# A change to a kernel

A Trainium2 kernel in raw Bass. Each change is traced through the code before it is run; then its result is given, and at the end why.

## The inputs

From the reference program:

~~~python
D_MODEL = 1024
BATCH = 1
SEQ = 256
DEPTH = 2
N_META = 16
NORM_EPS = 1e-6
RWKV_HEADS = 8
RWKV_HEAD_DIM = 64
RWKV_WIDTH = RWKV_HEADS * RWKV_HEAD_DIM
LORA_W = 64
LORA_A = 64
LORA_G = 128
RWKV_IN = 3 * RWKV_WIDTH + LORA_W + LORA_A + LORA_G
GN_EPS = 64e-5
LRU_BLOCKS = 8
LRU_BLOCK = 64
LRU_WIDTH = LRU_BLOCKS * LRU_BLOCK
CONV_WIDTH = 4
LRU_C = 8.0
EVEN_IN = RWKV_IN + 2 * LRU_WIDTH
EVEN_MIX = RWKV_WIDTH + LRU_WIDTH
GLA_HEADS = 4
GLA_DK = 128
GLA_DV = 256
GLA_KEY_WIDTH = GLA_HEADS * GLA_DK
GLA_VAL_WIDTH = GLA_HEADS * GLA_DV
GLA_LORA = 16
GLA_TAU = 16.0
GLA_CHUNK = 64
ODD_IN = 2 * GLA_KEY_WIDTH + 2 * GLA_VAL_WIDTH + GLA_LORA
N_GROUPS = 4
EXPERTS_PER_GROUP = 8
N_EXPERTS = N_GROUPS * EXPERTS_PER_GROUP
TOP_K = 2
EXPERT_FF = 256
N_EVEN = (DEPTH + 1) // 2
N_ODD = DEPTH // 2
kernel_name = 'hybrid_rwkv7_rglru_gla_hmoe'
~~~

The reference program's inputs, by name, type and shape:

~~~text
x: float32 [1, 256, 1024]
meta: float32 [16, 1024]
e_norm: float32 [1, 1024]
e_w_in: float32 [1, 1024, 2816]
e_mu: float32 [1, 1792]
e_decay0: float32 [1, 512]
e_decay_up: float32 [1, 64, 512]
e_iclr0: float32 [1, 512]
e_iclr_up: float32 [1, 64, 512]
e_gate_up: float32 [1, 128, 512]
e_k_k: float32 [1, 512]
e_k_a: float32 [1, 512]
e_r_k: float32 [1, 512]
e_ln_g: float32 [1, 512]
e_ln_b: float32 [1, 512]
e_conv_w: float32 [1, 4, 512]
e_conv_b: float32 [1, 512]
e_lru_wa: float32 [1, 8, 64, 64]
e_lru_ba: float32 [1, 512]
e_lru_wx: float32 [1, 8, 64, 64]
e_lru_bx: float32 [1, 512]
e_lru_lambda: float32 [1, 512]
e_w_out: float32 [1, 1024, 1024]
o_norm: float32 [1, 1024]
o_w_in: float32 [1, 1024, 3088]
o_g_up: float32 [1, 16, 512]
o_g_b: float32 [1, 512]
o_head_gain: float32 [1, 1024]
o_w_out: float32 [1, 1024, 1024]
m_norm: float32 [2, 1024]
m_w_group: float32 [2, 1024, 4]
m_b_group: float32 [2, 4]
m_w_router: float32 [2, 1024, 32]
m_b_router: float32 [2, 32]
m_w_gate: float32 [2, 32, 1024, 256]
m_w_up: float32 [2, 32, 1024, 256]
m_w_down: float32 [2, 32, 256, 1024]
final_norm: float32 [1024]
~~~

## The kernel

This version passes the check below. Parts that the changes do not touch are left out, as marked.

~~~python
from contextlib import ExitStack
import concourse.bass as bass
from concourse import mybir
ALU = mybir.AluOpType
ACT = mybir.ActivationFunctionType
AXX = mybir.AxisListType.X
F32 = mybir.dt.float32
BF16 = mybir.dt.bfloat16
I32 = mybir.dt.int32
U32 = mybir.dt.uint32
P = 128
D = 1024
KD = D // P
META = 16
SEQ = 256
T = META + SEQ
L = 64
NC = 5
TP = NC * L
PAD = TP - T
EPS = 1e-6
GN_EPS = 64e-5
E_IN = 2816
O_IN = 3088
NE = 32
NG = 4
FF = 256
NPAIR = NE // 2
NIT = NPAIR // 2
SLOTS = 64
SLAB = 4 * TP
FAR = 4096.0
TILES = [(META, P), (META + P, P), (0, META)]
PV = {}
# ... lines 35 to 40 left out
NPV = _at
O_GROUPS = [(2048, 16), (0, 256), (256, 256), (512, 256), (768, 256)] + [(1024 + 256 * i, 256) for i in range(4)] \
    + [(2064 + 256 * i, 256) for i in range(4)]
O_UNITS = [1, 2, 2, 2, 2, 3, 3, 3, 3, 2, 2, 2, 2]
E_TILES = [14, 15, 16, 17, 18, 19, 20, 21, 12, 13, 4, 5, 6, 7, 0, 1, 2, 3, 8, 9, 10, 11]
def program(nc, a, out, y_dram):
    ctx = ExitStack()
    with ctx:
        def sb(name, shape, dt=F32):
            return ctx.enter_context(nc.sbuf_tensor(name, shape, dt))
        def sem(name):
            return ctx.enter_context(nc.semaphore(name))
        ps = ctx.enter_context(nc.psum_tensor("ps", [P, 8, 512], F32))
        RA = sb("RA", [P, 12288])
        W = sb("W", [P, 21 * SLAB])
        U = sb("U", [P, 8192])
# ... lines 57 to 61 left out
        before = sb("before", [P, P])
# ... lines 63 to 72 left out
        BI = sb("BI", [P, NG + NE])
# ... lines 74 to 79 left out
        tokp = sb("tokp", [P, 2, 3])
        def arr(first, *dims):
            n = 1
            for d in dims:
                n *= d
            v = W[:, first * SLAB:first * SLAB + n]
            names = " ".join("abcdef"[:len(dims)])
            return v.rearrange(f"p ({names}) -> p {names}", **{"abcdef"[i]: d for i, d in enumerate(dims)}) \
                if len(dims) > 1 else v
        block = ctx.enter_context(nc.Block())
        S = {}
        def s(name):
            if name not in S:
                S[name] = sem(name)
            return S[name]
        xtok = U[:, 0:3 * D].rearrange("p (t d) -> p t d", t=3)
        xnE = arr(19, KD, T)
        rT, kT, vT, aT, LW, CUM, EX, KK, KM = (arr(i, 4, TP) for i in (0, 1, 2, 3, 17, 18, 6, 7, 8))
        AR = arr(9, 4, NC, 2, L)
        Kt, Bt, BV, GT = (arr(i, 4, TP) for i in (11, 12, 13, 14))
        mixT = arr(15, 8, T)
        MA = arr(19, NC, 4, 2, L)
        MB = arr(17, NC, 4, 2, L)
        CT = arr(1, NC, 4, L)
        X, XT, YY = (arr(i, NC, 4, L) for i in (3, 4, 5))
        Vtk, Ktk, Btk = (arr(i, NC, 4, L) for i in (6, 7, 8))
        RH = W[:, 2 * SLAB:2 * SLAB + 256].rearrange("p (j v) -> p j v", j=4)
        nSA = W[:, 2 * SLAB + 256:2 * SLAB + 512].rearrange("p (j v) -> p j v", j=4)
        oT = arr(11, 4, TP)
        ST = W[:, 12 * SLAB:12 * SLAB + 256].rearrange("p (j v) -> p j v", j=4)
        STn = W[:, 12 * SLAB + 256:12 * SLAB + 512].rearrange("p (j v) -> p j v", j=4)
        raw = W[:, 4 * SLAB:4 * SLAB + 4 * 273].rearrange("p (s t) -> p s t", s=4)
        WA, GD, DT = (W[:, 5 * SLAB + i * T:5 * SLAB + (i + 1) * T] for i in range(3))
        rs = W[:, 6 * SLAB:6 * SLAB + T]
        xb, gb, xc, ga, gi, t1, t2, hh, aa = (arr(i, 4, T + 3 if i == 9 else T) for i in (9, 10, 11, 12, 13, 17, 18, 7, 8))
        lora = W[:, 14 * SLAB + 512:14 * SLAB + 1024]
        pvr = W[:, 14 * SLAB + 1024:14 * SLAB + 1152]
        gup = W[:, 14 * SLAB:14 * SLAB + 512]
        lruw = sb("lruw", [P, 2, 4, L])
        wring = RA[:, :].rearrange("p (s k c) -> p s k c", s=6, k=KD)
        wout = U[:, :].rearrange("p (k d) -> p k d", k=KD)
        sq = xnE
        xnO = arr(19, KD, TP)
        qO, kO = arr(0, 4, TP), arr(1, 4, TP)
        rr = arr(2, 8, T)
        Vo = arr(4, 3, D)
        rsO = W[:, 6 * SLAB + 600:6 * SLAB + 600 + T]
        LA, CU, QE, KDc, EA, QH, KH = (arr(i, 4, TP) for i in (7, 8, 9, 10, 11, 12, 13))
        EB = arr(18, 4, TP)
        PT = arr(14, 3, 4, L)
        PTt = W[:, 17 * SLAB:17 * SLAB + 768].rearrange("p (s h t) -> p s h t", s=3, h=4)
        gdT = W[0:16, 14 * SLAB + 800:14 * SLAB + 800 + T]
        kdt = arr(15, 3, 4, P)
        SG = [arr(17, 4, FF), arr(18, 4, FF)]
        oG = arr(12, 8, TP)
        sqG = arr(10, 8, T)
        elast = sb("elast", [P, 4, NC])
        gupO = sb("gupO", [16, 4 * P])
        PLACE = {1: (0, 0), 2: (0, 1), 3: (1, 0), 4: (1, 1), 0: (2, 0)}
        slot_w = [RA[:, 0:12288].rearrange("p (e w) -> p e w", e=2), W[:, 0:12288].rearrange("p (e w) -> p e w", e=2)]
        xpart = U[:, 0:3072].bitcast(BF16).rearrange("p (t x d) -> p t x d", t=2, x=3)
        xmeta = U[0:96, 3072:3584].bitcast(BF16)
        xgT = U[:, 3584:5632].rearrange("p (k t) -> p k t", k=KD)
        sil, hid = U[:, 5632:5888], U[:, 5888:6144]
        hidT = U[:, 6144:6400].rearrange("p (k t) -> p k t", k=2)
        Rb = U[:, 6400:6656].bitcast(BF16).rearrange("p (t c) -> p t c", t=2)
        Rm = U[0:96, 6656:6784].bitcast(BF16)
        tbs = U[:, 6784:6806].rearrange("p (b x) -> p b x", b=2)
        sel = U[:, 6806:6814].rearrange("p (b x) -> p b x", b=2)
        ix = U[:, 6816:6818]
        inext, icur = (U[:, i:i + 2].bitcast(U32) for i in (6820, 6822))
        wnext, wcur = U[:, 6824:6826], U[:, 6826:6828]
        yst = W[:, 12288:14336].rearrange("p (s d) -> p s d", s=2)
        rest = W[:, 14336:17408].rearrange("p (u d) -> p u d", u=6)
        AT = [slice(0, P), slice(0, P), slice(32, 32 + META)]
        yrow = W[:, 12288:18432].rearrange("p (t x d) -> p t x d", t=3, x=2)
        at = [18432]
        def rt(*dims, dt=F32):
            n = 1
            for d in dims:
                n *= d
            w = n if dt != BF16 else (n + 1) // 2
            v = W[:, at[0]:at[0] + w]
            at[0] += w
            if dt != F32:
                v = v.bitcast(dt)[:, 0:n]
            names = " ".join("abcd"[:len(dims)])
            return v.rearrange(f"p ({names}) -> p {names}", **{"abcd"[i]: d for i, d in enumerate(dims)}) \
                if len(dims) > 1 else v
        rsM = rt(T)
        LG = rt(3, NG + NE)
# ... lines 171 to 177 left out
        VV = rt(3, NPAIR, 12, dt=BF16)
        fnb = arr(0, D)
        fss = rt(2)
        assert at[0] <= 19 * SLAB
        @block.sync
        def _(sp):
# ... lines 184 to 195 left out
            def experts(y):
                p0 = sp_passes[y - 1]
                gate, up = (a[key][y].rearrange("e (p k) f -> p e (k f)", k=KD) for key in ("m_w_gate", "m_w_up"))
                down = a["m_w_down"][y].rearrange("e (p k) d -> p e (k d)", k=2)
                def pair(slot, i, it):
                    sp.wait_ge(s("gu_done"), 2 * it + slot + 1)
                    sp.dma_start(slot_w[slot][:, :, 0:2048], gate[:, bass.ds(i, 2), :]).then_inc(s(f"ld_gu{slot}"), 16)
                    sp.dma_start(slot_w[slot][:, :, 2048:4096], up[:, bass.ds(i, 2), :]).then_inc(s(f"ld_gu{slot}"), 16)
                    sp.wait_ge(s("rows_done"), 2 * it + slot + 1)
                    sp.dma_start(slot_w[slot][:, :, 4096:6144], down[:, bass.ds(i, 2), :]).then_inc(s(f"ld_d{slot}"), 16)
                first = p0 * NIT
                pair(0, 0, first)
                sp.wait_ge(s("res_add"), KD * (y + 1))
                pair(1, 2, first)
                with sp.Fori(1, NIT) as n:
                    for slot in range(2):
                        pair(slot, 4 * n + 2 * slot, n + first)
                sp.wait_ge(s("npass"), y + 1)
                passes = sp_passes[y] = sp.value_load(np_i[0:1, y:y + 1], min_val=1, max_val=5)
                with sp.If(passes > 1):
                    with sp.Fori(1, passes) as q:
                        with sp.Fori(0, NIT) as n:
                            for slot in range(2):
                                pair(slot, 4 * n + 2 * slot, (q + p0) * NIT + n)
            sp.wait_ge(s("proj_done"), 22)
            experts(0)
# ... lines 222 to 238 left out
        def _(act):
            act_passes = {-1: 0}
            n_link = [0]
            def link(ins):
                n_link[0] += 1
                ins.then_inc(s("act_chain"), 1)
                act.wait_ge(s("act_chain"), n_link[0])
# ... lines 246 to 263 left out
            def load_router(y):
                act.dma_start(wr[:, :, 0:NG], a["m_w_group"][y].rearrange("(p k) c -> p k c", k=KD)).then_inc(s("ld_wr"), 16)
                act.dma_start(wr[:, :, NG:], a["m_w_router"][y].rearrange("(p k) c -> p k c", k=KD)).then_inc(s("ld_wr"), 16)
                act.dma_start(BI[:, 0:NG], a["m_b_group"][y:y + 1, :].broadcast_to([P, NG])).then_inc(s("ld_bi"), 16)
                act.dma_start(BI[:, NG:], a["m_b_router"][y:y + 1, :].broadcast_to([P, NE])).then_inc(s("ld_bi"), 16)
# ... lines 269 to 293 left out
            def aux(u, *ins_of):
                act.wait_ge(s("aux_done"), u + 1)
                nc.scalar.activation(*ins_of[:3], **ins_of[3]).then_inc(s("aux_evac"), 1)
# ... lines 297 to 376 left out
            def norm(i, dst, scratch, after):
                for k in range(KD):
                    act.wait_ge(s(after[0]), after[1] + (k if after[0] == "res_add" else 0))
                    nc.scalar.activation(sq[:, k], hT[:, k], ACT.Square).then_inc(s("nsq"), 1)
                act.wait_ge(s("nss"), i)
                nc.scalar.activation(scratch, ps[:, 7, 0:T], ACT.Sqrt, bias=epsb[:, 0:1], scale=1.0 / D) \
                    .then_inc(s("nrs"), 1)
            def experts(y):
# ... lines 385 to 409 left out
                def gathered(it):
                    act.wait_ge(s("g_done"), it + 1)
                    for b in range(2):
                        ins = nc.scalar.activation(xgT[:, 2 * b:2 * b + 2], ps[:, b, :].rearrange("p (k t) -> p k t", k=2),
                                                   ACT.Copy)
                    ins.then_inc(s("xga"), 1)
                def tables(it):
                    act.wait_ge(s("tb_done"), it + 1)
                    nc.scalar.activation(tbs, ps[:, 5, 256:278].rearrange("p (b x) -> p b x", b=2), ACT.Copy) \
                        .then_inc(s("tb_evac"), 1)
                def step(it, more):
                    for b in range(2):
                        i = 2 * it + b
                        act.wait_ge(s("gu_done"), i + 3)
                        nc.scalar.activation(sil, ps[:, 4, 0:FF], ACT.Silu).then_inc(s("sil"), 1)
                        if b == 1 and more:
                            gathered(it + 1)
                        if b == 0 and more:
                            tables(it + 1)
                        act.wait_ge(s("ht_done"), i + 1)
                        nc.scalar.activation(hidT, ps[:, 5, 0:FF].rearrange("p (k t) -> p k t", k=2),
                                             ACT.Copy).then_inc(s("hte"), 1)
                        act.wait_ge(s("rows_done"), i + 3)
# ... lines 433 to 436 left out
                with act.Fori(0, passes) as q:
                    tables((q + p0) * NIT)
                    gathered((q + p0) * NIT)
                    with act.Fori(0, NIT - 1) as n:
                        step((q + p0) * NIT + n, True)
                    step((q + p0) * NIT + NIT - 1, False)
                act.wait_ge(s("scat"), y + 1)
                for n, (t0, cnt) in enumerate(TILES):
# ... lines 445 to 452 left out
            for n in range(29):
# ... lines 454 to 461 left out
                elif n < 21:
                    g, t = (n - 9) // 3, (n - 9) % 3
                    rows = 64 if t == 2 else P
                    args = (Vo[0:rows, t, g * 256:(g + 1) * 256], b[0:rows, 0:256], ACT.Copy)
                else:
                    args = (rr[:, n - 21], b[:, 0:T], ACT.Silu)
# ... lines 468 to 475 left out
                            .then_inc(s("gx_evac"), 1)
                    act.wait_ge(s("gx_evac"), 4)
                    link(nc.scalar.activation(EA[:, :, PAD:TP], LA[:, :, PAD:TP], ACT.Abs))
                    link(nc.scalar.activation(EA[:, :, PAD:TP], EA[:, :, PAD:TP], ACT.Exp, scale=-1.0))
                    nc.scalar.activation(EA[:, :, PAD:TP], EA[:, :, PAD:TP], ACT.Ln, bias=1.0).then_inc(s("gln"), 1)
                if n == 10:
                    act.wait_ge(s("cu_set"), 1)
                    nc.scalar.activation(EB, CU, ACT.Exp).then_inc(s("ge"), 1)
                    act.wait_ge(s("kd_in"), 1)
                    nc.scalar.activation(EA, EA, ACT.Exp).then_inc(s("ge"), 1)
                if n == 13:
                    act.wait_ge(s("kdt_done"), 1)
                    for sl in range(3):
                        rows = 64 if sl == 2 else P
                        ins = nc.scalar.activation(kdt[0:rows, sl], ps[0:rows, 4 + sl, :].rearrange("p (h k) -> p h k", h=4),
                                                   ACT.Copy)
                    ins.then_inc(s("kdt_set"), 1)
                if n >= 12 and n % 2 == 0 and n < 24:
                    i = (n - 12) // 2
                    act.wait_ge(s("lev_in"), i + 1)
                    e = (EB, EA)[i % 2]
                    nc.scalar.activation(e, e, ACT.Exp).then_inc(s("lev_e"), 1)
            for i in range(NC):
                act.wait_ge(s("og_done"), i + 1)
                nc.scalar.activation(oG[:, :, i * L:(i + 1) * L], ps[:, i % 2, :].rearrange("p (x t) -> p x t", x=8),
                                     ACT.Copy).then_inc(s("og_evac"), 1)
            act.wait_ge(s("og_evac"), NC)
            for x in range(8):
                nc.scalar.activation(sqG[:, x], oG[:, x, PAD:TP], ACT.Square).then_inc(s("og_sq"), 1)
            for h in range(4):
                act.wait_ge(s("og_ss"), h + 1)
                nc.scalar.activation(LA[:, h, 0:T], ps[:, 4 + h, 0:T], ACT.Sqrt, bias=epsb[:, 0:1], scale=1.0 / 256) \
                    .then_inc(s("og_rs"), 1)
            experts(1)
            for n in range(2):
                act.wait_ge(s("fin_h"), n + 1)
                link(nc.scalar.activation(yrow[:, n, 1, :], yrow[:, n, 0, :], ACT.Square, accum_out=fss[:, n:n + 1]))
                nc.scalar.activation(fss[:, n:n + 1], fss[:, n:n + 1], ACT.Sqrt, bias=epsb[:, 0:1], scale=1.0 / D) \
                    .then_inc(s("fin_rs"), 1)
        @block.gpsimd
        def _(pool):
            pool_passes = {-1: 0}
            n_link = [0]
            def link(ins):
                n_link[0] += 1
                ins.then_inc(s("pool_chain"), 1)
                pool.wait_ge(s("pool_chain"), n_link[0])
            def keep(dst, src, pattern, base, mult=1, op=ALU.is_ge):
                link(pool.affine_select(out=dst, in_=src, pattern=pattern, compare_op=op, fill=0.0, base=base,
                                        channel_multiplier=mult))
# ... lines 526 to 530 left out
            for h in range(2):
                r = slice(64 * h, 64 * h + 64)
                link(pool.memset(onesbd[r, r], 1.0))
                keep(id64[r, :], ones[r, 0:64], [[-1, 64]], 0, op=ALU.is_equal)
# ... lines 535 to 537 left out
            for h in range(2):
                r = slice(64 * h, 64 * h + 64)
                for lev in range(6):
                    m = 1 << lev
# ... lines 542 to 546 left out
            for b in range(2):
                pool.sem_inc(s(f"y_free{b}"), 1)
            pool.iota(iota_b[:, :], [[1, SLOTS]], base=0, channel_multiplier=0, allow_small_or_imprecise_dtypes=True)
            for i in range(8):
                pool.memset(rev[:, i:i + 1], float(8 - i))
# ... lines 552 to 556 left out
            def experts(y):
                p0 = pool_passes[y - 1]
                for n, (_, cnt) in enumerate(TILES):
                    for hf in range(2):
                        pool.wait_ge(s("part1"), 6 * y + 2 * n + hf + 1)
                        if n == 2:
                            pool.wait_ge(s("rest1"), 6 * y + 2 * n + hf)
                        c = slice(hf * 512, hf * 512 + 512)
                        one = xpart[:, n, 0, c] if n < 2 else xmeta[32:32 + META, c]
                        pool.tensor_tensor(rest[AT[n], 2 * n + hf], rest[AT[n], 2 * n + hf], one, ALU.subtract) \
                            .then_inc(s("rest1"), 1)
                pool.wait_ge(s("rest1"), 6 * y + 6)
                for n, (_, cnt) in enumerate(TILES):
                    for hf in range(2):
                        pool.wait_ge(s("part2"), 6 * y + 2 * n + hf + 1)
                        if n == 2:
                            pool.wait_ge(s("part3"), 6 * y + 2 * n + hf)
                        c = slice(hf * 512, hf * 512 + 512)
                        two = xpart[:, n, 1, c] if n < 2 else xmeta[32:32 + META, c]
                        three = xpart[:, n, 2, c] if n < 2 else xmeta[64:64 + META, c]
# ... lines 577 to 580 left out
                with pool.Fori(0, passes) as q:
                    with pool.Fori(0, NIT) as n:
                        it = (q + p0) * NIT + n
                        for b in range(2):
# ... lines 585 to 587 left out
                            pool.indirect_dma_start(out=y_dram, out_offset=bass.IndirectOffsetOnAxis(ap=icur[:, b:b + 1], axis=0),
                                                    in_=yst[:, b, :], in_offset=None,
                                                    bounds_check=last_out, oob_is_err=False).then_inc(s(f"y_st{b}"), 16)
                        for b in range(2):
                            pool.wait_ge(s(f"y_st{b}"), it * 16 + 16)
# ... lines 593 to 597 left out
        def _(pe):
# ... lines 599 to 603 left out
            for n, (t0, cnt) in enumerate(TILES):
                for k in range(KD):
                    b = 2 * n + k // 4 if n < 2 else 4
                    o = ps[:, b, (k % 4) * P:(k % 4) * P + cnt] if n < 2 else ps[:, b, k * META:(k + 1) * META]
                    ins = pe.transpose(o, xtok[0:cnt, n, k::KD], ident[0:cnt, 0:cnt])
                    if k % 4 == 3 and (n < 2 or k == 7):
                        ins.then_inc(s("h_tr"), 1)
            pe.wait_ge(s("ld_pv"), 240)
# ... lines 612 to 618 left out
            def proj(n):
                if n >= 4:
                    pe.wait_ge(s("proj_evac"), n - 3)
                if n % 2 == 0:
                    g = n // 2
                    pe.wait_ge(s(f"ld_w{g % 6}"), 16 * (g // 6 + 1))
                for k in range(KD):
                    if n == 0:
                        pe.wait_ge(s("xn0"), k + 1)
                    ins = pe.matmul(ps[:, n % 4, 0:T], wring[:, (n // 2) % 6, k, (n % 2) * P:(n % 2) * P + P],
                                    xnE[:, k], start=(k == 0), stop=(k == KD - 1))
                ins.then_inc(s("proj_done"), 1)
            def aux(u, *pairs, n=T):
                if u >= 5:
                    pe.wait_ge(s("aux_evac"), u - 3)
                for out_rows, lhs, rhs in pairs:
                    ins = pe.matmul(ps[out_rows, 4 + u % 4, 0:n], lhs, rhs, start=True, stop=True)
                ins.then_inc(s("aux_done"), 1)
            full = slice(0, P)
            for n in range(10):
                proj(n)
# ... lines 640 to 642 left out
            for g in range(2):
                for j in range(4):
                    aux(1 + 4 * g + j, *[(slice(64 * h, 64 * h + 64), lruw[64 * h:64 * h + 64, g, j],
                                          xc[64 * h:64 * h + 64, j]) for h in range(2)])
            for n in range(10, 18):
# ... lines 648 to 650 left out
            for g in range(2):
                r = slice(64 * g, 64 * g + 64)
                for j in range(4):
                    aux(9 + 4 * g + j, (full, lora[r, j * P:(j + 1) * P], WA[r, :]))
            for j in range(4):
                aux(17 + j, (full, gup[:, j * P:(j + 1) * P], GD[:, :]))
            proj(18)
            proj(19)
            pe.wait_ge(s("delta_in"), 1)
            pe.wait_ge(s("consts"), 2)
            for j in range(4):
                aux(21 + j, (full, onesbd[:, :], Bt[:, j]), n=TP)
            proj(20)
            proj(21)
            pe.wait_ge(s("delta_in"), 2)
            for j in range(4):
                aux(25 + j, (full, onesbd[:, :], KK[:, j]), n=TP)
            pe.wait_ge(s("delta_in"), 3)
            pe.wait_ge(s("aux_evac"), 29)
            for c in range(NC):
                t = slice(c * L, (c + 1) * L)
                if c >= 1:
                    pe.wait_ge(s("pm_evac"), c)
                    pe.wait_ge(s("tok_evac"), c)
                for j in range(4):
                    for h in range(2):
                        r = slice(64 * h, 64 * h + 64)
                        ar = AR[r, j, c].rearrange("p x t -> p (x t)")
                        pe.matmul(ps[r, 0, j * P:(j + 1) * P], Bt[r, j, t], ar, start=True, stop=True)
                        pe.matmul(ps[r, 1, j * P:(j + 1) * P], Kt[r, j, t], ar, start=True, stop=True)
                        pe.matmul(ps[r, 2, 256 + j * L:256 + (j + 1) * L], vT[r, j, t], id64[r, :], start=True, stop=True)
                        pe.matmul(ps[r, 3, j * L:(j + 1) * L], Kt[r, j, t], id64[r, :], start=True, stop=True)
                        ins = pe.matmul(ps[r, 3, 256 + j * L:256 + (j + 1) * L], Bt[r, j, t], id64[r, :],
                                        start=True, stop=True)
                ins.then_inc(s("pm_done"), 1)
            pe.wait_ge(s("pm_evac"), NC)
            for n in range(5 * NC):
                c = n % NC
                pe.wait_ge(s("x_set"), n + 1)
                if n >= 2:
                    pe.wait_ge(s("y_evac"), n - 1)
                for j in range(4):
                    for h in range(2):
                        r = slice(64 * h, 64 * h + 64)
                        ins = pe.matmul(ps[r, 4 + n % 2, j * L:(j + 1) * L], CT[r, c, j], X[r, c, j],
                                        start=True, stop=True)
                ins.then_inc(s("y_done"), 1)
                pe.wait_ge(s("y_evac"), n + 1)
                if n >= 2:
                    pe.wait_ge(s("z_used"), n - 1)
                for j in range(4):
                    for h in range(2):
                        r = slice(64 * h, 64 * h + 64)
                        lhs, rhs = (XT[r, c, j], YY[r, c, j]) if n < 4 * NC else (YY[r, c, j], XT[r, c, j])
                        ins = pe.matmul(ps[r, 6 + n % 2, j * L:(j + 1) * L], lhs, rhs, start=True, stop=True)
                ins.then_inc(s("z_done"), 1)
            pe.wait_ge(s("z_used"), 5 * NC)
            pe.wait_ge(s("pm_evac"), NC)
            pe.wait_ge(s("tok_evac"), NC)
            for c in range(NC):
                t = slice(c * L, (c + 1) * L)
                pe.wait_ge(s("st_set"), c + 1)
                def heads(bank, *terms, js=range(4)):
                    for j in js:
                        for i, (lhs, rhs) in enumerate(terms):
                            for h in range(2):
                                r = slice(64 * h, 64 * h + 64)
                                ins = pe.matmul(ps[r, bank, j * L:(j + 1) * L], lhs(r, j), rhs(r, j),
                                                start=(i == 0), stop=(i == len(terms) - 1))
                    return ins
                heads(0, (lambda r, j: AR[r, j, c, 0], lambda r, j: ST[r, j]),
                      (lambda r, j: MB[r, c, j, 0], lambda r, j: Vtk[r, c, j])).then_inc(s("rh_done"), 1)
                out_terms = ((lambda r, j: ST[r, j], lambda r, j: AR[r, j, c, 1]),
                             (lambda r, j: Vtk[r, c, j], lambda r, j: MB[r, c, j, 1]))
                if c >= 1:
# ... lines 726 to 743 left out
            def out_proj(y):
                pe.wait_ge(s("ld_wout"), 16 * (y + 1))
                pe.wait_ge(s("mix_ready"), y + 1)
                for m in range(KD):
                    if m >= 4:
                        pe.wait_ge(s("res_add"), KD * y + m - 3)
                    for k in range(8):
                        ins = pe.matmul(ps[:, m % 4, 0:T], wout[:, k, m::KD], mixT[:, k], start=(k == 0), stop=(k == 7))
                    ins.then_inc(s("res_done"), 1)
            def norm(i):
                for k in range(KD):
                    pe.wait_ge(s("nsq"), 8 * i + k - 7)
                    ins = pe.matmul(ps[:, 7, 0:T], ones[:, :], sq[:, k], start=(k == 0), stop=(k == KD - 1))
                ins.then_inc(s("nss"), 1)
            def experts(y):
# ... lines 759 to 762 left out
                for m in range(2):
                    for n, (t0, cnt) in enumerate(TILES):
                        half = min(64, cnt - 64 * m)
                        for k in range(KD if half > 0 else 0):
                            ins = pe.matmul(ps[64 * m:64 * m + half, 6, n * 36:n * 36 + 36],
                                            xnE[:, k, t0 + 64 * m:t0 + 64 * m + half], wr[:, k, :],
                                            start=(k == 0), stop=(k == KD - 1))
                ins.then_inc(s("lg_done"), 1)
# ... lines 771 to 776 left out
                M = META
# ... lines 778 to 842 left out
                with pe.Fori(0, passes) as q:
# ... lines 844 to 846 left out
                    with pe.Fori(0, NIT - 1) as n:
                        step((q + p0) * NIT + n, n, True)
                    step((q + p0) * NIT + NIT - 1, NIT - 1, False)
                pe.sem_inc(s("pe_end"), 1)
                if y == 0:
                    for n, (t0, cnt) in enumerate(TILES):
                        pe.wait_ge(s("y_sum"), n + 1)
                        for k in range(KD):
                            bk = 2 * n + k // 4 if n < 2 else 4
                            o = ps[:, bk, (k % 4) * P:(k % 4) * P + cnt] if n < 2 else ps[:, bk, k * META:(k + 1) * META]
                            ins = pe.transpose(o, yrow[0:cnt, n, 0, k::KD], ident[0:cnt, 0:cnt])
                            if k % 4 == 3 and (n < 2 or k == 7):
                                ins.then_inc(s("h_tr"), 1)
                else:
# ... lines 861 to 872 left out
            def decayed_rows():
                pe.wait_ge(s("kd_set"), 1)
                pe.wait_ge(s("gx_evac"), 4)
                for h in range(4):
                    for c in range(NC):
                        sl, half = PLACE[c]
                        ins = pe.matmul(ps[64 * half:64 * half + 64, 4 + sl, h * P:(h + 1) * P],
                                        KDc[:, h, c * L:(c + 1) * L], ident[:, :], start=True, stop=True)
                ins.then_inc(s("kdt_done"), 1)
            def pairs(i):
# ... lines 883 to 889 left out
                for h in range(4):
                    for c in (1, 2, 3, 4, 0):
                        sl, half = PLACE[c]
                        bk, o = (4 + 2 * (i % 2), sl * 256) if sl < 2 else (5 + 2 * (i % 2), 0)
                        ins = pe.matmul(ps[64 * half:64 * half + 64, bk, o + h * L:o + (h + 1) * L],
                                        kk[:, h, c * L:(c + 1) * L], qq[:, h, c * L:(c + 1) * L], start=True, stop=True)
                ins.then_inc(s("pt_done"), 1)
            for g, (c0, w) in enumerate(O_GROUPS):
                pe.wait_ge(s(f"ld_w{g % 6}"), 16 * (g // 6 + 1 + (2 if g % 6 < 5 else 1)))
                wg = wring[:, g % 6]
                if g == 0:
                    todo = [(slice(0, 16), T, lambda k: wg[:, k, 0:16], lambda k: xnO[:, k, PAD:TP])]
                elif 5 <= g < 9:
                    todo = [(slice(0, cnt), 256, lambda k, c=c0_, n=cnt: xnO[:, k, c:c + n], lambda k: wg[:, k, :])
                            for c0_, cnt in ((L, P), (3 * L, P), (0, L))]
                else:
                    todo = [(slice(0, P), T, lambda k, m=m: wg[:, k, m * P:(m + 1) * P], lambda k: xnO[:, k, PAD:TP])
                            for m in range(2)]
                for rows, n, lhs, rhs in todo:
                    if unit >= 4:
                        pe.wait_ge(s("oproj_evac"), unit - 3)
                    for k in range(KD):
                        ins = pe.matmul(ps[rows, unit % 4, 0:n], lhs(k), rhs(k), start=(k == 0), stop=(k == KD - 1))
                    ins.then_inc(s("oproj"), 1)
                    unit += 1
                    if unit == 14:
                        decayed_rows()
                    if unit >= 15 and unit % 2 == 1 and unit < 29:
                        pairs((unit - 15) // 2)
                if g == 4:
                    for j in range(4):
                        pe.matmul(ps[:, 4 + j, 0:T], gupO[:, j * P:(j + 1) * P], gdT, start=True, stop=True) \
                            .then_inc(s("gx"), 1)
            pe.wait_ge(s("oproj_evac"), 29)
            pe.wait_ge(s("pt_used"), 7)
            pe.wait_ge(s("kdt_set"), 1)
            def state_in(c):
                sl, half = PLACE[c]
                r = slice(64 * half, 64 * half + 64)
                for h in range(4):
                    ins = pe.matmul(ps[:, 2 + 2 * (c % 3) + h // 2, (h % 2) * 256:(h % 2) * 256 + 256], kdt[r, sl, h, :],
                                    Vo[r, sl, h * 256:(h + 1) * 256], start=True, stop=True)
                ins.then_inc(s("sg_done"), 1)
            for c in range(3):
                state_in(c)
            for c in range(NC):
                sl, half = PLACE[c]
                r = slice(64 * half, 64 * half + 64)
                pe.wait_ge(s("sg_set"), 4 * c + 1)
                if c >= 2:
                    pe.wait_ge(s("og_evac"), c - 1)
                for m in range(2):
                    for h in range(4):
                        for x in range(2):
                            o = ps[64 * m:64 * m + 64, c % 2, (2 * h + x) * L:(2 * h + x + 1) * L]
                            v0 = x * P + 64 * m
                            pe.matmul(o, SG[c % 2][:, h, v0:v0 + 64], QE[:, h, c * L:(c + 1) * L], start=True, stop=False)
                            ins = pe.matmul(o, Vo[r, sl, h * 256 + v0:h * 256 + v0 + 64], PT[r, sl, h, :],
                                            start=False, stop=True)
                ins.then_inc(s("og_done"), 1)
                if c == 1:
                    state_in(3)
            for h in range(4):
                for x in range(2):
                    pe.wait_ge(s("og_sq"), 2 * h + x + 1)
                    ins = pe.matmul(ps[:, 4 + h, 0:T], ones[:, :], sqG[:, 2 * h + x], start=(x == 0), stop=(x == 1))
                ins.then_inc(s("og_ss"), 1)
            out_proj(1)
            experts(1)
        @block.vector
        def _(v):
            v_passes = {-1: 0}
            n_link = [0]
            def link(ins):
                n_link[0] += 1
                ins.then_inc(s("dve_chain"), 1)
                v.wait_ge(s("dve_chain"), n_link[0])
            def col(name, j):
                return pv[:, PV[name] + j:PV[name] + j + 1]
            tt = v.tensor_tensor
            stt = v.scalar_tensor_tensor
            v.memset(epsb[:, 0:1], EPS)
            v.memset(epsb[:, 1:2], GN_EPS).then_inc(s("eps_set"), 1)
            for i in range(5):
                v.wait_ge(s("h_tr"), i + 1)
                if i < 4:
# ... lines 976 to 992 left out
            for k in range(KD):
                stt(out=xnE[:, k], in0=hT[:, k], scalar=gains[:, 0, k:k + 1], in1=rs, op0=ALU.mult, op1=ALU.mult) \
                    .then_inc(s("xn0"), 1)
            v.wait_ge(s("xn0"), KD)
# ... lines 997 to 1015 left out
            link(v.tensor_scalar(slam[:, 2], slam[:, 2], 0.0, None, ALU.max))
            link(stt(out=slam[:, 5], in0=slam[:, 5], scalar=2.0, in1=slam[:, 2], op0=ALU.mult, op1=ALU.add))
            v.tensor_scalar(slam[:, 5], slam[:, 5], -8.0, None, ALU.mult).then_inc(s("slam_set"), 1)
            v.wait_ge(s("proj_evac"), 4)
            for j in range(4):
                cw = [pv[:, PV["conv_w"] + 4 * i + j:PV["conv_w"] + 4 * i + j + 1] for i in range(4)]
                link(v.tensor_scalar(xc[:, j], xb[:, j, 3:T + 3], cw[3], col("conv_b", j), ALU.mult, ALU.add))
                for i in range(3):
                    link(stt(out=xc[:, j], in0=xb[:, j, i:i + T], scalar=cw[i], in1=xc[:, j], op0=ALU.mult, op1=ALU.add))
            v.sem_inc(s("conv"), 1)
            v.wait_ge(s("proj_evac"), 8)
# ... lines 1027 to 1029 left out
            def shift(i, dst, m):
                v.wait_ge(s("proj_evac"), 9 + i)
                q = raw[:, i % 4]
                link(tt(DT, q[:, 0:T], q[:, 1:T + 1], ALU.subtract))
                stt(out=dst, in0=DT, scalar=col("mu", m), in1=q[:, 1:T + 1], op0=ALU.mult, op1=ALU.add) \
                    .then_inc(s("shifted"), 1)
                v.wait_ge(s("shifted"), i + 1)
# ... lines 1037 to 1040 left out
            link(tt(xb[:, :, 0:T], aa, aa, ALU.mult))
            stt(out=t1, in0=xb[:, :, 0:T], scalar=1.0, in1=t1, op0=ALU.add, op1=ALU.mult).then_inc(s("lru_in"), 1)
            shift(3, kT[:, 1, PAD:TP], 5)
            v.wait_ge(s("lru_a"), 9)
# ... lines 1045 to 1058 left out
            link(last)
            tt(Bt, KK, KK, ALU.mult).then_inc(s("delta_in"), 1)
            v.wait_ge(s("aux_evac"), 17)
            link(v.tensor_scalar(LW, EX, -0.6065306597126334, None, ALU.mult))
# ... lines 1063 to 1066 left out
            def ch(x):
                return x.rearrange("p j (c t) -> p (j c) t", t=L)
# ... lines 1069 to 1074 left out
            v.wait_ge(s("exps"), 1)
            tt(ar[:, :, 0], ch(KK), ch(EX), ALU.mult).then_inc(s("ex_used"), 1)
            for j in range(4):
                last = v.tensor_scalar(KM[:, j], aT[:, j], col("k_a", j), omka[:, j:j + 1], ALU.mult, ALU.add)
# ... lines 1079 to 1083 left out
            v.tensor_copy(dlast[:, :, :], EX.rearrange("p j (c t) -> p j c t", t=L)[:, :, :, L - 1])
            tt(ar[:, :, 1], ch(rT), ch(EX), ALU.mult).then_inc(s("ex_used"), 1)
            shift(13, vT[:, 3, PAD:TP], 11)
            for j in range(4):
# ... lines 1088 to 1090 left out
            tt(Kt, KM, EX, ALU.mult)
            tt(Bt, Bt, EX, ALU.mult).then_inc(s("delta_in"), 1)
            v.wait_ge(s("aux_evac"), 29)
            link(tt(BV, BV, vT, ALU.mult))
            def over(m, n):
                return m[:, None, :].to_broadcast([P, n, m.shape[-1]]) if len(m.shape) == 2 else None
# ... lines 1097 to 1106 left out
            def wide(m):
                return m.unsqueeze(1).to_broadcast([P, 4 * NC, L])
# ... lines 1109 to 1111 left out
            def couple(lev, c):
                return tt(CT[:, c], MA[:, c, :, 0], m_lev[:, lev].unsqueeze(1).to_broadcast([P, 4, L]), ALU.mult)
# ... lines 1114 to 1159 left out
            def res_add(y):
                for m in range(KD):
                    v.wait_ge(s("res_done"), KD * y + m + 1)
                    tt(hT[:, m], hT[:, m], ps[:, m % 4, 0:T], ALU.add).then_inc(s("res_add"), 1)
                v.wait_ge(s("res_add"), KD * (y + 1))
            def norm(i, gain, scratch, dst):
                v.wait_ge(s("nrs"), i)
                link(v.reciprocal(scratch, scratch))
                for k in range(KD):
                    stt(out=dst[:, k], in0=hT[:, k], scalar=gains[:, gain, k:k + 1], in1=scratch,
                        op0=ALU.mult, op1=ALU.mult).then_inc(s("xn"), 1)
            def wide3(x, n):
                return x.unsqueeze(2).to_broadcast([P, 3, n])
            def first_max(dst, src, top, n, tmp):
                link(tt(tmp, src, wide3(top, n), ALU.is_equal))
                link(tt(tmp, tmp, rev[:, 8 - n:].unsqueeze(1).to_broadcast([P, 3, n]), ALU.mult))
                link(v.tensor_reduce(gsum, tmp, AXX, ALU.max))
                link(tt(dst, tmp, wide3(gsum, n), ALU.is_equal))
            def experts(y):
# ... lines 1179 to 1243 left out
                def onehot(n):
                    for t in range(2):
                        tt(Rb[:, t].rearrange("p (e c) -> p e c", e=4), iota_b[:, :].unsqueeze(1).to_broadcast([P, 4, SLOTS]),
                           RM[:, t, bass.ds(4 * n, 4)].unsqueeze(2).to_broadcast([P, 4, SLOTS]), ALU.is_equal)
                    tt(Rm.rearrange("p (e c) -> p e c", e=4), iota_b[0:96, :].unsqueeze(1).to_broadcast([96, 4, SLOTS]),
                       RMx[0:96, bass.ds(4 * n, 4)].unsqueeze(2).to_broadcast([96, 4, SLOTS]), ALU.is_equal) \
                        .then_inc(s("R_set"), 1)
                def gathered(it):
                    v.wait_ge(s("g_done"), it + 1)
                    for b in range(2):
                        ins = v.tensor_copy(xgT[:, 4 + 2 * b:6 + 2 * b], ps[:, 2 + b, :].rearrange("p (k t) -> p k t", k=2))
                    ins.then_inc(s("xgd"), 1)
                def tables(it):
# ... lines 1257 to 1261 left out
                    v.wait_ge(s("tbl"), it * 6 + 1)
                    stt(out=ix, in0=tbs[:, :, 2], scalar=-FAR, in1=ix, op0=ALU.mult, op1=ALU.add).then_inc(s("tbl"), 1)
                    v.wait_ge(s("tbl"), it * 6 + 2)
                    stt(out=ix, in0=sel[:, :, 0], scalar=float(T), in1=ix, op0=ALU.mult, op1=ALU.add).then_inc(s("tbl"), 1)
                    v.tensor_reduce(wnext, sel[:, :, 1:4], AXX, ALU.add)
                    v.wait_ge(s("tbl"), it * 6 + 3)
# ... lines 1268 to 1270 left out
                def step(it, n, more):
# ... lines 1272 to 1282 left out
                    for b in range(2):
                        i = 2 * it + b
                        v.wait_ge(s("sil"), i + 1)
                        tt(hid, sil, ps[:, 4, FF:2 * FF], ALU.mult).then_inc(s("hid"), 1)
                        if b == 1 and more:
                            gathered(it + 1)
# ... lines 1289 to 1304 left out
                for n, (t0, cnt) in enumerate(TILES):
                    if y == 1 and n == 2:
                        v.wait_ge(s(f"ld_y{n}"), 32 * (y + 1))
                        continue
# ... lines 1309 to 1342 left out
            v.wait_ge(s("ge"), 1)
            v.tensor_copy(elast[:, :, :], EB.rearrange("p j (c t) -> p j c t", t=L)[:, :, :, L - 1])
            link(tt(QE, qO, EB, ALU.mult))
            v.wait_ge(s("ge"), 2)
            tt(KDc, kO, EA, ALU.mult).then_inc(s("kd_set"), 1)
            v.wait_ge(s("kd_set"), 1)
            def halves(x, m):
                return flat(x).rearrange("p (b x r) -> p b x r", x=2, r=m)
            def level_in(i):
                m = L >> (i + 1)
                nb = SLAB // (2 * m)
                e, c = halves((EB, EA)[i % 2], m), halves(CU, m)
                ref = c[:, :, 0, m - 1:m].to_broadcast([P, nb, m])
                tt(e[:, :, 0], ref, c[:, :, 0], ALU.subtract)
                tt(e[:, :, 1], c[:, :, 1], ref, ALU.subtract).then_inc(s("lev_in"), 1)
            def pt_add(i):
                v.wait_ge(s("pt_done"), i + 1)
                mask = id64[:, :] if i == 0 else m_lev[:, 6 - i]
                for rows, sl, bk, n in ((slice(0, P), slice(0, 2), 4 + 2 * (i % 2), 8),
                                        (slice(0, 64), slice(2, 3), 5 + 2 * (i % 2), 4)):
                    dst = (PT if i == 0 else PTt)[rows, sl].rearrange("p s h t -> p (s h) t")
                    mk = mask[rows].unsqueeze(1).to_broadcast([rows.stop, n, L])
                    ins = tt(dst, ps[rows, bk, 0:n * L].rearrange("p (x t) -> p x t", t=L), mk, ALU.mult)
                ins.then_inc(s("pt_used"), 1)
                v.wait_ge(s("pt_used"), i + 1)
                if i:
                    tt(PT[:, 0:2], PT[:, 0:2], PTt[:, 0:2], ALU.add)
                    link(tt(PT[0:64, 2], PT[0:64, 2], PTt[0:64, 2], ALU.add))
            level_in(0)
            for i in range(6):
                m = L >> (i + 1)
                if i < 5:
                    level_in(i + 1)
                v.wait_ge(s("lev_e"), i + 1)
                if i >= 1:
                    v.wait_ge(s("pt_done"), i + 1)
                e = halves((EB, EA)[i % 2], m)
                tt(halves(KH, m)[:, :, 0], halves(kO, m)[:, :, 0], e[:, :, 0], ALU.mult)
                tt(halves(QH, m)[:, :, 1], halves(qO, m)[:, :, 1], e[:, :, 1], ALU.mult).then_inc(s("qk_set"), 1)
                v.wait_ge(s("qk_set"), i + 1)
                pt_add(i)
            pt_add(6)
            v.memset(SG[0], 0.0).then_inc(s("sg_set"), 1)
            for c in range(NC - 1):
                v.wait_ge(s("sg_done"), c + 1)
                if c >= 1:
                    v.wait_ge(s("og_done"), c)
                v.wait_ge(s("sg_set"), 4 * c + 1)
                for h in range(4):
                    stt(out=SG[(c + 1) % 2][:, h], in0=SG[c % 2][:, h], scalar=elast[:, h, c:c + 1],
                        in1=ps[:, 2 + 2 * (c % 3) + h // 2, (h % 2) * 256:(h % 2) * 256 + 256], op0=ALU.mult, op1=ALU.add) \
                        .then_inc(s("sg_set"), 1)
            v.wait_ge(s("oproj_evac"), 29)
            for x in range(8):
                ins = v.tensor_scalar(rr[:, x], rr[:, x], col("gain", x), None, ALU.mult)
            link(ins)
            for h in range(4):
                v.wait_ge(s("og_rs"), h + 1)
                link(v.reciprocal(LA[:, h, 0:T], LA[:, h, 0:T]))
                for x in range(2):
                    link(tt(rr[:, 2 * h + x], rr[:, 2 * h + x], LA[:, h, 0:T], ALU.mult))
                    ins = tt(mixT[:, 2 * h + x], oG[:, 2 * h + x, PAD:TP], rr[:, 2 * h + x], ALU.mult)
            ins.then_inc(s("mix_ready"), 1)
            res_add(1)
            experts(1)
            v.wait_ge(s("ld_fn"), 16)
            v.wait_ge(s("y_sum"), 5)
            for n in range(2):
                v.wait_ge(s("hr_done"), n + 1)
                rows = yrow[:, n, 0].rearrange("p (d k) -> p k d", k=KD)
                for hf in range(2):
                    ins = tt(rows[:, 4 * hf:4 * hf + 4], rows[:, 4 * hf:4 * hf + 4],
                             ps[:, 2 * n + hf, :].rearrange("p (k d) -> p k d", k=4), ALU.add)
                ins.then_inc(s("fin_h"), 1)
            for n in range(2):
                v.wait_ge(s("fin_rs"), n + 1)
                link(v.reciprocal(fss[:, n:n + 1], fss[:, n:n + 1]))
                stt(out=yrow[:, n, 0], in0=yrow[:, n, 0], scalar=fss[:, n:n + 1], in1=fnb, op0=ALU.mult, op1=ALU.mult) \
                    .then_inc(s("out_set"), 1)
_INS = ['x', 'meta', 'e_norm', 'e_w_in', 'e_mu', 'e_decay0', 'e_decay_up', 'e_iclr0', 'e_iclr_up', 'e_gate_up', 'e_k_k',
# ... lines 1423 to 1425 left out
def kernel(**inputs):
    import numpy as _np
    import concourse.bacc as _bacc
    from concourse.bass_utils import run_bass_kernel_spmd as _run
    nc = _bacc.Bacc("TRN2", target_bir_lowering=False, num_devices=1)
    arrays, args = {}, {}
    for name in _INS:
        x = _np.ascontiguousarray(inputs[name])
        arrays[f"in_{name}_dram"] = x
        args[name] = nc.dram_tensor(f"in_{name}_dram", x.shape, mybir.dt.from_np(x.dtype), kind="ExternalInput").ap()
    out = nc.dram_tensor("out_0_dram", (1, SEQ, D), F32, kind="ExternalOutput").ap()
    y_rows = nc.dram_tensor("y_rows", (2 * T, D), F32).ap()
# ... lines 1438 to 1441 left out
~~~

## The check

Each version is built for the chip and then run in the instruction-level simulator with its race detector on. The run must end, and the outputs must be finite and agree with the reference within bounds. A version can fail by a data race, a semaphore race, a deadlock, NaN or inf, wrong values, a read of memory that it has not written, or a refusal by the build. The simulator fills memory that was never written with NaN and refuses most reads of bytes that still belong to an earlier tile.

## Change 1, to the kernel above

~~~diff
--- before.py
+++ after.py
@@ -497,7 +497,7 @@
                     nc.scalar.activation(e, e, ACT.Exp).then_inc(s("lev_e"), 1)
             for i in range(NC):
                 act.wait_ge(s("og_done"), i + 1)
-                nc.scalar.activation(oG[:, :, i * L:(i + 1) * L], ps[:, i % 2, :].rearrange("p (x t) -> p x t", x=8),
+                nc.scalar.activation(oG[:, :, i * L:(i + 1) * L], ps[:, i, :].rearrange("p (x t) -> p x t", x=8),
                                      ACT.Copy).then_inc(s("og_evac"), 1)
             act.wait_ge(s("og_evac"), NC)
             for x in range(8):
@@ -672,19 +672,24 @@
                 if c >= 1:
                     pe.wait_ge(s("pm_evac"), c)
                     pe.wait_ge(s("tok_evac"), c)
+                HALF = (slice(0, 64), slice(64, P))
                 for j in range(4):
-                    for h in range(2):
-                        r = slice(64 * h, 64 * h + 64)
-                        ar = AR[r, j, c].rearrange("p x t -> p (x t)")
-                        pe.matmul(ps[r, 0, j * P:(j + 1) * P], Bt[r, j, t], ar, start=True, stop=True)
-                        pe.matmul(ps[r, 1, j * P:(j + 1) * P], Kt[r, j, t], ar, start=True, stop=True)
+                    for r in HALF:
+                        pe.matmul(ps[r, 0, j * P:(j + 1) * P], Bt[r, j, t], AR[r, j, c].rearrange("p x t -> p (x t)"),
+                                  start=True, stop=True)
+                    for r in HALF:
+                        pe.matmul(ps[r, 1, j * P:(j + 1) * P], Kt[r, j, t], AR[r, j, c].rearrange("p x t -> p (x t)"),
+                                  start=True, stop=True)
+                    for r in HALF:
                         pe.matmul(ps[r, 2, 256 + j * L:256 + (j + 1) * L], vT[r, j, t], id64[r, :], start=True, stop=True)
+                    for r in HALF:
                         pe.matmul(ps[r, 3, j * L:(j + 1) * L], Kt[r, j, t], id64[r, :], start=True, stop=True)
+                    for r in HALF:
                         ins = pe.matmul(ps[r, 3, 256 + j * L:256 + (j + 1) * L], Bt[r, j, t], id64[r, :],
                                         start=True, stop=True)
                 ins.then_inc(s("pm_done"), 1)
             pe.wait_ge(s("pm_evac"), NC)
-            for n in range(5 * NC):
+            def couple_x(n):
                 c = n % NC
                 pe.wait_ge(s("x_set"), n + 1)
                 if n >= 2:
@@ -695,6 +700,11 @@
                         ins = pe.matmul(ps[r, 4 + n % 2, j * L:(j + 1) * L], CT[r, c, j], X[r, c, j],
                                         start=True, stop=True)
                 ins.then_inc(s("y_done"), 1)
+            couple_x(0)
+            for n in range(5 * NC):
+                c = n % NC
+                if n + 1 < 5 * NC:
+                    couple_x(n + 1)
                 pe.wait_ge(s("y_evac"), n + 1)
                 if n >= 2:
                     pe.wait_ge(s("z_used"), n - 1)
@@ -923,32 +933,37 @@
             pe.wait_ge(s("oproj_evac"), 29)
             pe.wait_ge(s("pt_used"), 7)
             pe.wait_ge(s("kdt_set"), 1)
-            def state_in(c):
+            for u in range(2 * (NC - 1)):
+                c, pair = u // 2, u % 2
                 sl, half = PLACE[c]
                 r = slice(64 * half, 64 * half + 64)
-                for h in range(4):
-                    ins = pe.matmul(ps[:, 2 + 2 * (c % 3) + h // 2, (h % 2) * 256:(h % 2) * 256 + 256], kdt[r, sl, h, :],
+                if u >= 3:
+                    pe.wait_ge(s("sg_set"), 2 * (u - 3) + 3)
+                for h in (2 * pair, 2 * pair + 1):
+                    ins = pe.matmul(ps[:, 5 + u % 3, (h % 2) * 256:(h % 2) * 256 + 256], kdt[r, sl, h, :],
                                     Vo[r, sl, h * 256:(h + 1) * 256], start=True, stop=True)
                 ins.then_inc(s("sg_done"), 1)
-            for c in range(3):
-                state_in(c)
+                if u == 2:
+                    for cs in ((1, 2), (3, 4), (0,)):
+                        for h in range(4):
+                            for x in range(2):
+                                for m in range(2):
+                                    for d in cs:
+                                        sd, hd = PLACE[d]
+                                        rd = slice(64 * hd, 64 * hd + 64)
+                                        v0 = h * 256 + x * P + 64 * m
+                                        pe.matmul(ps[64 * m:64 * m + 64, d, (2 * h + x) * L:(2 * h + x + 1) * L],
+                                                  Vo[rd, sd, v0:v0 + 64], PT[rd, sd, h, :],
+                                                  start=(h == 0 and x == 0), stop=False)
             for c in range(NC):
-                sl, half = PLACE[c]
-                r = slice(64 * half, 64 * half + 64)
                 pe.wait_ge(s("sg_set"), 4 * c + 1)
-                if c >= 2:
-                    pe.wait_ge(s("og_evac"), c - 1)
-                for m in range(2):
-                    for h in range(4):
-                        for x in range(2):
-                            o = ps[64 * m:64 * m + 64, c % 2, (2 * h + x) * L:(2 * h + x + 1) * L]
+                for h in range(4):
+                    for x in range(2):
+                        for m in range(2):
                             v0 = x * P + 64 * m
-                            pe.matmul(o, SG[c % 2][:, h, v0:v0 + 64], QE[:, h, c * L:(c + 1) * L], start=True, stop=False)
-                            ins = pe.matmul(o, Vo[r, sl, h * 256 + v0:h * 256 + v0 + 64], PT[r, sl, h, :],
-                                            start=False, stop=True)
+                            ins = pe.matmul(ps[64 * m:64 * m + 64, c, (2 * h + x) * L:(2 * h + x + 1) * L],
+                                            SG[c % 2][:, h, v0:v0 + 64], QE[:, h, c * L:(c + 1) * L], start=False, stop=True)
                 ins.then_inc(s("og_done"), 1)
-                if c == 1:
-                    state_in(3)
             for h in range(4):
                 for x in range(2):
                     pe.wait_ge(s("og_sq"), 2 * h + x + 1)
@@ -1384,13 +1399,13 @@
             pt_add(6)
             v.memset(SG[0], 0.0).then_inc(s("sg_set"), 1)
             for c in range(NC - 1):
-                v.wait_ge(s("sg_done"), c + 1)
                 if c >= 1:
                     v.wait_ge(s("og_done"), c)
                 v.wait_ge(s("sg_set"), 4 * c + 1)
                 for h in range(4):
+                    v.wait_ge(s("sg_done"), 2 * c + h // 2 + 1)
                     stt(out=SG[(c + 1) % 2][:, h], in0=SG[c % 2][:, h], scalar=elast[:, h, c:c + 1],
-                        in1=ps[:, 2 + 2 * (c % 3) + h // 2, (h % 2) * 256:(h % 2) * 256 + 256], op0=ALU.mult, op1=ALU.add) \
+                        in1=ps[:, 5 + (2 * c + h // 2) % 3, (h % 2) * 256:(h % 2) * 256 + 256], op0=ALU.mult, op1=ALU.add) \
                         .then_inc(s("sg_set"), 1)
             v.wait_ge(s("oproj_evac"), 29)
             for x in range(8):
~~~

### Trace

1. The hunks in order.
   - ACT evacuation: the source bank changes from `i % 2` to `i`, destination `oG`, semaphores `og_done`/`og_evac`.
   - PE chunk products: the two halves are issued side by side per product; banks 0 to 3, `pm_done`.
   - PE inverse loop: `couple_x(n)` is split out and called one trip ahead; banks 4+n%2 and 6+n%2, semaphores `x_set`, `y_evac`, `y_done`, `z_used`.
   - PE state terms: eight units u in banks 5+u%3, with `sg_set` and `sg_done`. The local Vo·PT terms move to u == 2 in banks 0 to 4.
   - PE output loop: only the SG·QE terms remain, accumulating into bank c. The `og_evac` wait is gone.
   - DVE state loop: `sg_done` is waited on per pair, and the bank index follows the new layout. The `og_done` wait stays.

2. ACT evacuation. Chunk i goes to bank i, i = 0..4, and PE's last write is `ps[64 * m:64 * m + 64, c, ...]` followed by `og_done`. Trip 0 reads bank 0 after `og_done` 1, trip 2 bank 2 after 3, trip 4 bank 4 after 5. Are all 512 columns written? (2h+x)·64 for h 0..3 and x 0..1 covers 0 to 511, and m covers both partition halves. Producer and reader match.

3. Chunk products. For j=0 the new order is bank 0 rows 0-63, bank 0 rows 64-127, bank 1 twice, bank 2 twice, then bank 3 in two column ranges. The outputs are the same set as before. Could two row tiles collide in one bank? The operands on rows r write PSUM partitions r, so the pair uses different column tiles and different quadrants. The Trainium skill's PSUM page places the measured collision of two TensorE row tiles in one bank × quadrant; these pairs never share a quadrant. The last matmul of the trip still carries `pm_done`, and matmuls complete in program order. No fault here.

4. Inverse loop. `couple_x(0)` waits for `x_set` 1. Trip 0 calls `couple_x(1)`, which waits for `x_set` 2 and writes bank 5, then waits for `y_evac` 1 and writes bank 6. Trip 1 calls `couple_x(2)`: `x_set` 3, `y_evac` 1, bank 4 again, whose y(0) has been evacuated. Trip 23 calls `couple_x(24)`; trip 24 calls none. Y banks are guarded by `y_evac` n-1 and Z banks by `z_used` n-1. Can `x_set` n+2 depend on z(n)? A chunk recurs every 5 trips, so the data needs only z(n-4). The order in which DVE issues `x_set` and `z_used` lies in left-out lines, so this stays open and is not guessed at.

5. Accumulation bits in banks 0 to 4. At u == 2, for each (d, m), `start=(h == 0 and x == 0)` fires once, on the first matmul into that bank and half. It clears the bits of bank d on quadrants of m only. The other seven column ranges find clear bits and overwrite. The later SG terms have `start=False` and add. For cs=(1,2), `PLACE` gives row tiles 0 and 64, but bank 1 always takes rows 0-63 and bank 2 rows 64-127; (3,4) behaves alike, and 0 stands alone. Row tiles do not share a bank. By these bits the sums are right if reached.

6. Are banks 0 to 7 free at that point? Before the block PE waits for `oproj_evac` 29 (banks 0-3), `pt_used` 7 and `kdt_set` 1 (banks 4-7). Those waits also cover `Vo`, `PT` and `kdt`. Free.

7. State units, PE side. u=0,1 (c=0) go to banks 5 and 6, u=2 (c=1, pair 0) to bank 7, u=3 to bank 5, u=4 and 5 (c=2) to banks 6 and 7, u=6 and 7 (c=3) to banks 5 and 6. The wait is `pe.wait_ge(s("sg_set"), 2 * (u - 3) + 3)`:
   - u=3: 3
   - u=4: 5
   - u=5: 7
   - u=6: 9
   - u=7: 11

   DVE raises `sg_set` to 1 at the memset, then by 1 per head. After unit u' it stands at 2u'+3, so the number names the previous user of the bank exactly. DVE reads `5 + (2 * c + h // 2) % 3`, the same bank. As a bank guard it is correct.

8. Can `sg_set` reach 7 while PE is still inside the u loop? DVE by hand:
   - c=0: `sg_set` ≥ 1 holds. Heads 0,1 wait for `sg_done` 1, heads 2,3 for `sg_done` 2. `sg_set` goes 2, 3, 4, 5. PE passes u=3 at 3 and u=4 at 5.
   - c=1: the kept lines `if c >= 1: v.wait_ge(s("og_done"), c)` come first, so DVE waits for `og_done` ≥ 1 before any head of c=1.

   Where is `og_done` raised? By `ins.then_inc(s("og_done"), 1)` in PE's `for c in range(NC)` loop, which stands after the whole `for u in range(2 * (NC - 1))` loop at the same indentation. The block nested under `if u == 2` increments nothing. PE issues u=3 and u=4, then at u=5 waits for `sg_set` 7, while `sg_set` is 5.

9. Is there a way round the cycle? The sixth and seventh increments of `sg_set` are DVE's heads of c=1, behind `og_done` 1. Its only printed increment is behind PE's u=5 wait. PE and DVE each take their own stream in order, so neither reaches a later instruction. ACT is itself waiting for `og_done` 1 and raises neither semaphore. The old code had `state_in(0..2)` without such waits, then the output of chunks 0 and 1, and only then `state_in(3)`, so `og_done` 1 was reachable. The new code puts units 5 to 7 ahead of every output. The cycle does not depend on timing.

10. The remaining output loop. Chunk c waits for `sg_set` 4c+1, that is, SG[c%2] fully written. DVE's overwrite of SG[(c+1)%2] is held by `og_done` c, which is exactly the needed guard and the other arm of the cycle. Dropping the `og_evac` wait is harmless, since each chunk owns a bank. The later `og_ss` writes to banks 4-7 follow `og_sq`, which follows `og_evac` NC.

11. Weighing. The printed lines show no race and no wrong sum before the GLA state section. The inverse loop's run-ahead depends on unseen DVE lines, and if it were out of step the likely form would again be a stall. The certain fault is the cycle PE u=5 (`sg_set` 7) against DVE c=1 (`og_done` 1), met on every schedule. The forecast is a hang in the GLA state section.

Verdict before the run: it deadlocks (chance of passing: 2 in 100).

### Result

The version failed with a data race.

~~~text
RaceCondition: Single-core race (core 0)
READ(W) without proper synchronization with prior op WRITE(W) which is DVE instruction #614, but this READ is only synchronized with DVE instructions through #613.
Prior Instruction I-5569 : DVE TensorTensor wait:S[pt_used]>=7 out=[dt.float32@W_set+17920:[[26880, 128], [1, 512]]] in=[dt.float32@W_set+17920:[[26880, 128], [1, 512]], dt.float32@W_set+21760:[[26880, 128], [1, 512]]] op=AluOpType.add 
Current Instruction I-3820 :  PE Matmult out=[dt.float32@ps_set+512:[[4096, 64], [1, 64]]] in=[dt.float32@W_set+17920:[[26880, 64], [1, 64]], dt.float32@W_set+5120:[[26880, 64], [1, 64]]] start_tensor_calc=True stop_tensor_calc=False tile_size=(64, 64) tile_position=(0, 0) 
~~~

## Why change 1 failed

Another version passed the same check. Against the failing version (the hunks that bear on the fault; one other is left out):

~~~diff
--- before.py
+++ after.py
@@ -130,7 +130,7 @@
         PTt = W[:, 17 * SLAB:17 * SLAB + 768].rearrange("p (s h t) -> p s h t", s=3, h=4)
         gdT = W[0:16, 14 * SLAB + 800:14 * SLAB + 800 + T]
         kdt = arr(15, 3, 4, P)
-        SG = [arr(17, 4, FF), arr(18, 4, FF)]
+        SG = [arr(i, 4, FF) for i in (17, 18, 19, 20, 8)]
         oG = arr(12, 8, TP)
         sqG = arr(10, 8, T)
         elast = sb("elast", [P, 4, NC])
@@ -944,6 +944,7 @@
                                     Vo[r, sl, h * 256:(h + 1) * 256], start=True, stop=True)
                 ins.then_inc(s("sg_done"), 1)
                 if u == 2:
+                    pe.wait_ge(s("sg_set"), 1)
                     for cs in ((1, 2), (3, 4), (0,)):
                         for h in range(4):
                             for x in range(2):
@@ -962,7 +964,8 @@
                         for m in range(2):
                             v0 = x * P + 64 * m
                             ins = pe.matmul(ps[64 * m:64 * m + 64, c, (2 * h + x) * L:(2 * h + x + 1) * L],
-                                            SG[c % 2][:, h, v0:v0 + 64], QE[:, h, c * L:(c + 1) * L], start=False, stop=True)
+                                            SG[c][:, h, v0:v0 + 64], QE[:, h, c * L:(c + 1) * L], start=False, stop=True,
+                                            skip_group_check=True)
                 ins.then_inc(s("og_done"), 1)
             for h in range(4):
                 for x in range(2):
@@ -1399,12 +1402,10 @@
             pt_add(6)
             v.memset(SG[0], 0.0).then_inc(s("sg_set"), 1)
             for c in range(NC - 1):
-                if c >= 1:
-                    v.wait_ge(s("og_done"), c)
                 v.wait_ge(s("sg_set"), 4 * c + 1)
                 for h in range(4):
                     v.wait_ge(s("sg_done"), 2 * c + h // 2 + 1)
-                    stt(out=SG[(c + 1) % 2][:, h], in0=SG[c % 2][:, h], scalar=elast[:, h, c:c + 1],
+                    stt(out=SG[c + 1][:, h], in0=SG[c][:, h], scalar=elast[:, h, c:c + 1],
                         in1=ps[:, 5 + (2 * c + h // 2) % 3, (h % 2) * 256:(h % 2) * 256 + 256], op0=ALU.mult, op1=ALU.add) \
                         .then_inc(s("sg_set"), 1)
             v.wait_ge(s("oproj_evac"), 29)
~~~

The reported pair is the last accumulation into `PT[:, 0:2]` on DVE and the first moved `Vo`·`PT` matmul on PE. `PT` is `arr(14, ...)`, and 14·1280 = 17920, the offset that both instructions name. In `pt_add(6)` the masked product raises `pt_used` to 7 with `ins.then_inc(s("pt_used"), 1)`. Only then come `tt(PT[:, 0:2], PT[:, 0:2], PTt[:, 0:2], ALU.add)`, DVE #614, and the linked add to `PT[0:64, 2]`. PE waits for `pt_used` 7, which covers #613. The units u = 0 to 2 take no `sg_set` wait, so the block under `if u == 2:` reads `PT` into bank 1 (`ps_set+512`, d = 1, m = 0) with nothing ordering the adds.

The deciding rule comes from the code: the increment precedes the write. In the passing kernel the same reads stood after `pe.wait_ge(s("sg_set"), 4 * c + 1)`, and the memset that raises `sg_set` to 1 is issued after the linked add has completed. The repair's `pe.wait_ge(s("sg_set"), 1)` restores that order, a cure. The Trainium skill's architecture page calls unsynchronised access by two engines a real hazard, so a chip could sum a stale `PT`; the six matmuls before it may often hide that (not run).

The trace in hindsight. Step 6 went wrong: "Those waits also cover `Vo`, `PT` and `kdt`." It took `pt_used` 7 to mean that `PT` was finished. The printed `pt_add` puts the increment on the masked product and both adds after it. The question should have been which instruction writes `PT` last, and which wait had covered it: `sg_set` 1.

The cycle of steps 8 and 9 follows from the printed code: `sg_set` stands at 5, u = 5 wants 7, and DVE wants `og_done` 1. It was not run, since the race stands earlier on PE, at u = 2. The passing version lacks it: DVE no longer waits for `og_done`, and five `SG` buffers replace that guard.

Step 11 therefore ranked the hang first wrongly. Step 3 closed too firmly: it cited the measured quadrant rule but not AWS's sentence on the PSUM page that different row tiles may not access one bank at the same time. The new order makes such pairs adjacent; no run on a chip settles it.

To carry over. When reads are moved ahead of a wait, find the last writer of each operand and check that a remaining wait covers that instruction, not an earlier one in the same helper whose semaphore merely bears a fitting name.
